# A change to a kernel

A Trainium2 kernel in raw Bass. Each change is traced through the code before it is run; then its result is given, and at the end why.

## The inputs

From the reference program:

~~~python
D_MODEL = 1024
BATCH = 1
SEQ = 1024
DEPTH = 1
D_SSM = 512
SSM_GROUP = 16
N_SSM_GROUPS = D_SSM // SSM_GROUP
SSM_STATE = 64
D_ATTN = D_MODEL - D_SSM
HEAD_DIM = 64
N_Q_HEADS = D_ATTN // HEAD_DIM
N_KV_HEADS = 2
Q_PER_KV = N_Q_HEADS // N_KV_HEADS
KV_DIM = N_KV_HEADS * HEAD_DIM
D_IN = D_SSM + D_ATTN + 2 * KV_DIM
WINDOW = 128
BLOCK = 128
N_BUCKETS = 32
MAX_DISTANCE = 128
D_FF = 2816
CONV_WIDTH = 3
N_MOD = 6
EPS = 1e-6
NEG_INF = -1e30
GRID_W = 64
CTX_LEN = 256
HG_DK = 128
HG_WIDTH = D_MODEL // 2
HG_HEADS = HG_WIDTH // HG_DK
HG_CHUNK = 64
SC_WIDTH = D_MODEL // 4
SC_TAPS = 3
SG_WIDTH = D_MODEL // 4
SG_HEADS = 4
SG_HEAD_DIM = SG_WIDTH // SG_HEADS
SG_CHUNK = 128
MIX_WIDTH = HG_WIDTH + SC_WIDTH + SG_WIDTH
HG_STATE_COLS = 3 * HG_WIDTH
IN_COLS = 5 * HG_WIDTH + 3 * SC_WIDTH + 2 * SG_WIDTH
ALPHA = (2 * DEPTH) ** 0.25
BETA = (8 * DEPTH) ** -0.25
TINY = 1e-30
O_Q = 3 * HG_WIDTH
O_G = 4 * HG_WIDTH
O_SC = 5 * HG_WIDTH
O_SG = O_SC + 3 * SC_WIDTH
def setup_inputs(seed=0):
    out = dict(first_inputs(seed))
    for name, value in second_inputs(seed + 1).items():
        if name != "x":
            out[name + "_2"] = value
    return out
def setup_inputs(seed=0):
    import zlib
    import numpy as np
    out = dict(_drawn_inputs(seed))
    spreads = {}
    factors = {'norm1_w': 3.841,
     'lam_re': 64.0,
     'lam_im': 29.76,
     'log_dt': 35.008,
     'ssm_b_re': 41.672,
     'ssm_b_im': 42.84,
     'ssm_c_re': 43.432,
     'ssm_c_im': 40.272,
     'b_glu': 8.0,
     'q_norm_w': 8.0,
     'k_norm_w': 8.0,
     'sinks': 173.711,
     'out_norm_ssm': 4.94,
     'out_norm_attn': 5.012,
     'norm2_w': 3.887,
     'conv_b': 8.0,
     'ctx_2': 85.911,
     'c_ctx_2': 5.48,
     'hg_norm_g_2': 2.819,
     'sg_ln_g_2': 2.716}
    for name, (base, spread) in spreads.items():
        noise = np.random.default_rng([zlib.crc32(name.encode()), seed]).standard_normal(out[name].shape)
        drawn = base * np.exp(spread * noise) if base else spread * noise
        out[name] = jnp.asarray(drawn.astype(out[name].dtype))
    for name, factor in factors.items():
        out[name] = (out[name] * factor).astype(out[name].dtype)
    return out
~~~

## The kernel

This version passes the check below. Parts that the changes do not touch are left out, as marked.

~~~python
import math
from contextlib import ExitStack
import numpy as np
import concourse.bass as bass
from concourse import mybir
F32 = mybir.dt.float32
BF16 = mybir.dt.bfloat16
I32 = mybir.dt.int32
U32 = mybir.dt.uint32
ALU = mybir.AluOpType
ACT = mybir.ActivationFunctionType
AX = mybir.AxisListType
P = 128
T = 1024
HALF = 512
D = 1024
KD = D // P
EPS = 1e-6
D_SSM, SSM_GROUP, N_GROUPS, SSM_STATE = 512, 16, 32, 64
U_TILES = D_SSM // P
S_TILES = N_GROUPS * SSM_STATE // P
SPU = S_TILES // U_TILES
HEAD_DIM, N_Q, N_KV = 64, 8, 2
D_ATTN = N_Q * HEAD_DIM
A_TILES = D_ATTN // P
KV_DIM = N_KV * HEAD_DIM
D_IN = D_SSM + D_ATTN + 2 * KV_DIM
WINDOW = 128
NB = T // WINDOW
N_BUCKETS, MAX_DISTANCE = 32, 128
NEG_INF = -1e30
D_FF = 2816
FT = D_FF // P
STEP = 8
STEPS = T // STEP
GRID_W = 64
GRID_H = T // GRID_W
CTX = 256
TT = CTX + T
HG_DK, HG_HEADS, HG_WIDTH = 128, 4, 512
SC_WIDTH, SG_WIDTH, SG_HEADS, SG_HD = 256, 256, 4, 64
# ... lines 42 to 48 left out
NCH = TT // CHUNK
# ... lines 50 to 52 left out
    exact = N_BUCKETS // 2
# ... lines 54 to 56 left out
RB = 384
def bucket_selection():
    sel = np.zeros((N_BUCKETS + 1, RB), np.float32)
# ... lines 60 to 80 left out
ARENA = 31400
class Kernel:
    def __init__(self, nc, ins, out, ctx):
        self.nc, self.ins, self.out, self.ctx = nc, ins, out, ctx
# ... lines 85 to 88 left out
        self.ones = self.sb("ones", [P, P])
        self.halves = self.sb("halves", [P, P])
        self.mod1 = self.sb("mod1", [P, 6, KD])
        self.mod2 = self.sb("mod2", [P, 6, KD, 2])
        self.gain = self.sb("gain", [P, 2, KD])
        self.cact = self.sb("cact", [P, 3, KD])
        self.xT = self.sb("xT", [P, KD, T])
        self.hT = self.sb("hT", [P, 2, KD, TT], BF16)
        self.eps = self.sb("eps", [P, 1])
        self.arena = self.sb("arena", [P, ARENA])
        self.sink = self.sb("sink", [P, N_Q])
        self.masks = self.sb("masks", [P, 2, len(LEVELS), P])
# ... lines 101 to 103 left out
        self.ps = ctx.enter_context(nc.psum_tensor("ps", [P, 8, HALF], F32))
        self.x_back, self.x_saved, self.c_in = self.sem("x_back"), self.sem("x_saved"), self.sem("c_in")
# ... lines 106 to 109 left out
    def sem(self, name):
        self.n_sems += 1
        s = self.stage_ctx.enter_context(self.nc.semaphore(f"{name}_{self.n_sems}"))
        self.stage_sems.append(s)
        return s
# ... lines 115 to 125 left out
    def col(self, name, i=0, n=1):
        r = ROW_OF[name] + i
        return self.vec[:, r:r + n]
    def ar(self, at, *shape):
        n = int(np.prod(shape))
        assert at + n <= ARENA, (at, n)
        v = self.arena[:, at:at + n]
        names = "abcd"[:len(shape)]
        if len(shape) == 1:
            return v
        return v.rearrange(f"p ({' '.join(names)}) -> p {' '.join(names)}",
                           **{x: s for x, s in zip(names, shape)})
# ... lines 138 to 147 left out
class WeightStream:
    def __init__(self, k, sources, used, raw_at, split_at, n_k=KD, width=P, n_raw=2, parts=None):
        self.sources, self.used, self.n_k, self.width = sources, used, n_k, width
# ... lines 151 to 157 left out
        self.loaded = [k.sem(f"weights_in{i}") for i in range(n_raw)]
        self.hi_done, self.lo_done = map(k.sem, ("hi_done", "lo_done"))
    def load(self, sp, n):
        r = n % self.n_raw
        if n >= self.n_raw:
            sp.wait_ge(self.lo_done, n - self.n_raw + 1)
        w = self.width // len(self.sources[n])
        for i, piece in enumerate(self.sources[n]):
            sp.dma_start(self.raw[:, r, :, i * w:(i + 1) * w], piece).then_inc(self.loaded[r], 16)
# ... lines 167 to 179 left out
def chained(eng, sem, start=0):
    count = [start]
    def link(instruction):
        count[0] += 1
        instruction.then_inc(sem, 1)
        eng.wait_ge(sem, count[0])
    return link
M_W = N_VT * P + T // P * D
M_BLOCKS = M_W + 2 * KD * D
def stage_load(k):
    nc, ins = k.nc, k.ins
    raw = k.ar(0, N_VT, P)
    x_rows = k.ar(N_VT * P, T // P, D)
    w = k.ar(M_W, 2, KD, D)
    w_src = ins["w_mod"].rearrange("o (k p) (m n) -> m p (o k) n", p=P, m=6)
    w_strips = w.rearrange("p m k (f g r) -> p m k f g r", g=4, r=32)
    blocks = k.ar(M_BLOCKS, 2, KD, 32)
# ... lines 197 to 202 stand in the diff
    mod_rows = [k.ps[:, 2 + m, 0:KD * 32] for m in range(2)]
    def row_view(name, n):
        a = ins[name]
# ... lines 206 to 222 left out
    with nc.Block() as block:
        @block.sync
        def _(sp):
            for t in range(T // P):
                sp.dma_start(x_rows[:, t, :], ins["x"][0, t * P:(t + 1) * P, :]).then_inc(x_in[t // 4], 16)
# ... lines 228 to 233 stand in the diff
            pool.memset(k.ones[:, :], 1.0).then_inc(made, 1)
            pool.memset(k.eps[:, :], EPS).then_inc(made, 1)
            pool.memset(k.halves[:, :], 0.0).then_inc(made, 1)
            pool.wait_ge(made, 4)
            pool.affine_select(out=k.ident[:, :], in_=k.ident[:, :], compare_op=ALU.not_equal, fill=1.0,
                               base=0, pattern=[[-1, P]], channel_multiplier=1).then_inc(made, 1)
            pool.wait_ge(made, 5)
            pool.memset(k.halves[0:64, 0:64], 1.0).then_inc(made, 1)
            pool.memset(k.halves[64:128, 64:128], 1.0).then_inc(made, 1)
        @block.scalar
# ... lines 244 to 254 stand in the diff
            for unit in range(n_units):
                g, f = divmod(unit, KD)
                pe.wait_ge(x_in[g], 16 * 4)
                if unit >= 6:
                    pe.wait_ge(copied, unit - 5)
                for n, t in enumerate(groups[g]):
# ... lines 261 to 272 stand in the diff
                m = i // 4
                pe.wait_ge(w_in[i], 16)
                for kt in range(2 * (i % 4), 2 * (i % 4) + 2):
                    for g in range(4):
                        last = pe.matmul(mod_rows[m][32 * g:32 * g + 1, :], k.cact[:, 0, kt:kt + 1],
# ... lines 278 to 283 stand in the diff
                g, f = divmod(unit, KD)
                dve.wait_ge(turned, unit + 1)
                dve.tensor_copy(k.xT[:, f, g * HALF:(g + 1) * HALF], k.ps[:, 2 + unit % 6, :]).then_inc(copied, 1)
            dve.wait_ge(turned, n_units + 1)
            dve.tensor_copy(k.vec[:, 0:min(N_ROWS, 4 * P)], k.ps[:, 0, 0:min(N_ROWS, 4 * P)]).then_inc(copied, 1)
            dve.tensor_copy(k.vec[:, 4 * P:N_ROWS], k.ps[:, 1, 0:N_ROWS - 4 * P]).then_inc(copied, 1)
            dve.wait_ge(copied, n_units + 2)
# ... lines 291 to 293 left out
            lb = k.col("hg_lb_2", 0, 2 * HG_HEADS)
            dve.tensor_tensor(p_exp, lb, lb, ALU.subtract).then_inc(subtracted, 1)
            dve.wait_ge(exped, 1)
            link(dve.reciprocal(p_sum, p_exp))
# ... lines 298 to 303 stand in the diff
                dve.wait_ge(mod_turned, m + 1)
                dve.tensor_tensor(k.mod1[:, m, :], blocks[:, m, :, 0], k.col("b_mod", m * KD, KD), ALU.add)
class LateModulation:
    def __init__(self, k):
        self.k = k
        w1, w2 = (k.ins[name].rearrange("o (k p) n -> p (o k) n", p=P) for name in ("w_mod", "ada_w_2"))
        self.chunks = [(w1[:, :, c:c + CTX], 1, c // P) for c in range(2 * D, 6 * D, CTX)] + \
                      [(w2[:, :, c:c + CTX], 2, c // P) for c in range(0, 6 * D, CTX)]
        self.w = [scratch_x(k)(2 * i * T, KD, 2, 4, 32) for i in range(3)]
        self.turned = k.ar(L_TURNED, 2, 32)
        self.made, self.taken, self.cleared, self.order = map(k.sem, ("late_made", "late_taken", "late_cleared", "late_order"))
        self.loaded = [k.sem(f"late_loaded{i}") for i in range(3)]
    def rows(self, c):
        return self.k.ps[:, 7 if c < LATE_ATT else 6 + c % 2, 0:CTX // 4]
    def sync(self, sp, chunks):
        for c in chunks:
            if c >= 3:
                sp.wait_ge(self.made, c - 2)
            sp.dma_start(self.w[c % 3].rearrange("p k f g r -> p k (f g r)"), self.chunks[c][0]).then_inc(self.loaded[c % 3], 16)
# ... lines 323 to 326 left out
    def pe(self, pe, chunks):
        for c in chunks:
            _, m, _ = self.chunks[c]
            pe.wait_ge(self.cleared, 1 if c < LATE_ATT else 2)
            pe.wait_ge(self.loaded[c % 3], 16 * (c // 3 + 1))
            same_bank = 1 if c <= LATE_ATT else 2
            if c >= same_bank:
                pe.wait_ge(self.taken, c + 1 - same_bank)
            for kt in range(KD):
                for g in range(4):
                    vectors = self.k.cact[:, 0, kt:kt + 1] if m == 1 else self.k.cact[:, 1:3, kt]
                    last = pe.matmul(self.rows(c)[32 * g:32 * g + m, :], vectors, self.w[c % 3][:, kt, :, g, :],
                                     start=kt == 0, stop=kt == KD - 1, skip_group_check=True)
            last.then_inc(self.made, 1)
# ... lines 341 to 365 left out
class Norm:
    def __init__(self, k, gain_index, src, dst, tiles, width, shift, weight, scale, centre=False, tokens=T, tmp_at=0,
                 split=None, bank=0, sum_banks=None, keep=False, eps=None):
        self.sum_banks = sum_banks or [bank + n for n in range(4)]
        self.k, self.gain_index, self.src, self.dst, self.tiles, self.width = k, gain_index, src, dst, tiles, width
        self.shift, self.weight, self.scale, self.centre, self.split, self.keep = shift, weight, scale, centre, split, keep
        self.halves = [(a, min(a + HALF, tokens)) for a in range(0, tokens, HALF)]
        width_of_half = min(HALF, tokens)
        self.sq = k.ar(tmp_at, 4, width_of_half)
        self.rstd = k.ar(tmp_at + 4 * width_of_half, tokens)
        self.centred_src = src if not centre else (dst or src)
        self.eps = k.eps[:, 0:1] if eps is None else eps
# ... lines 378 to 380 left out
            k.sem, ("sqd", "used", "summed", "normed", "meaned", "centred", "v_ord", "logged", "rooted", "hi_done", "final",
                    "norm_ready"))
    def steps(self, halves=(0, 1)):
        return [(n * self.tiles + t, n, a, b, t) for n, (a, b) in enumerate(self.halves) if n in halves
                for t in range(self.tiles)]
    def sum_bank(self, n):
        a, b = self.halves[n % 2]
        return self.k.ps[:, self.sum_banks[n], 0:b - a]
# ... lines 389 to 406 left out
    def pe_means(self, pe, halves=(0, 1)):
# ... lines 408 to 412 left out
    def pe_sums(self, pe, halves=(0, 1)):
        for n, (a, b) in enumerate(self.halves):
            if n in halves:
                pe.wait_ge(self.used, (n + 1) * self.tiles)
                pe.matmul(self.sum_bank(n), self.k.ones[:, :], self.rstd[:, a:b], start=True, stop=True).then_inc(self.summed, 1)
# ... lines 418 to 422 left out
    def pe(self, pe):
        if self.centre:
            self.pe_means(pe)
        self.pe_sums(pe)
    def act_square(self, act, i, a, b, t):
        if i >= 4:
            act.wait_ge(self.used, i - 3)
        if self.centre:
            act.wait_ge(self.centred, i + 1)
        if self.dst is None and self.split is not None and i == self.tiles:
            act.wait_ge(self.ready, self.tiles)
        act.activation(self.sq[:, i % 4, 0:b - a], self.centred_src(t)[:, a:b], ACT.Square)\
           .then_inc(self.sqd, 1)
    def act_squares(self, act, halves=(0, 1)):
        for i, n, a, b, t in self.steps(halves):
            self.act_square(act, i, a, b, t)
    def act_root(self, act, n, tile_by_tile=False):
        a, b = self.halves[n]
        if tile_by_tile:
            act.wait_ge(self.used, (n + 1) * self.tiles)
        else:
            act.wait_ge(self.summed, n + 1)
        act.activation(self.rstd[:, a:b], self.sum_bank(n), ACT.Ln, bias=self.eps, scale=1.0 / self.width)\
# ... lines 446 to 451 stand in the diff
                continue
            act.wait_ge(self.normed, i + 1)
            dst = self.scaled(i, a, b, t)
            how = dict(func=ACT.Copy) if self.shift is None else dict(func=ACT.Identity, bias=self.shift(t))
            if self.split is not None:
                act.activation(self.split(t, 0)[:, a:b], dst, **how).then_inc(self.hi_done, 1)
            if self.split is None or self.keep:
                act.activation(dst, dst, **how).then_inc(self.final, 1)
    def act_finish(self, act):
        for n in range(len(self.halves)):
            self.act_root(act, n)
        self.act_affine(act)
    def dve_gain(self, dve):
        self.link = link = chained(dve, self.v_ord)
        if self.scale is not None:
            g = self.k.gain[:, self.gain_index, :]
            link(dve.tensor_scalar(g, self.scale[0], 1.0, None, ALU.add))
            if self.scale[1] is not None:
                link(dve.tensor_tensor(g, g, self.scale[1], ALU.mult))
# ... lines 471 to 479 left out
    def dve_stats(self, dve, halves=(0, 1)):
        steps = self.steps(halves)
        lag = 2 if self.centre else 0
        for j in range(len(steps) + lag):
            if self.centre and j < len(steps):
                i, n, a, b, t = steps[j]
                self.dve_centre_tile(dve, i, n, a, b, t)
            if j >= lag:
                i, n, a, b, t = steps[j - lag]
                self.dve_add(dve, i, a, b, t)
    def dve_centre(self, dve):
        self.dve_gain(dve)
        self.dve_stats(dve)
# ... lines 493 to 499 left out
    def dve_split(self, dve, i, n, a, b, t):
# ... lines 501 to 506 left out
        else:
            dve.scalar_tensor_tensor(lo, value, self.shift(t), hi, ALU.add, ALU.subtract).then_inc(self.ready, 1)
    def dve_finish(self, dve, halves=(0, 1), tiles=None):
        steps = [x for x in self.steps(halves) if tiles is None or x[4] in tiles]
        if self.centre:
            dve.wait_ge(self.centred, steps[-1][0] + 1)
        for j in range(len(steps) + 2):
            if j < len(steps):
                self.dve_scale(dve, *steps[j])
            if self.split is not None and j >= 2:
                self.dve_split(dve, *steps[j - 2])
# ... lines 518 to 526 stand in the diff
A_V = A_K + 2 * T
A_BIAS = A_V + NB * KV_DIM
A_ATT = A_BIAS + N_Q * 2 * WINDOW
A_WK = A_ATT
A_STREAM = A_WK + KD * P
A_TAB = A_STREAM + 2 * KD * P + 32
# ... lines 533 to 535 left out
A_H = ARENA - KD * T
L_TURNED = ARENA - CTX // 4
QK_TILES = A_TILES + 1
def stream_units(k, pe, stream, units, rhs, made, read, wait_parts=None):
# ... lines 540 to 581 left out
class SsmParams:
# ... lines 583 to 589 left out
        self.b_bar, self.b_raw = (k.ar(at, 2, S_TILES, SSM_GROUP) for at in (A_BBAR, A_TMP))
        self.tmp = k.ar(A_TMP + 512, 2, S_TILES * SSM_GROUP)
        self.sel, self.ldt = k.ar(A_TMP + 1024, P), k.ar(A_TMP + 1024 + P, S_TILES)
# ... lines 593 to 599 left out
        self.dve, self.link = dve, chained(dve, self.order)
    def product(self, out, a, b, t):
        link, tt = self.link, self.dve.tensor_tensor
# ... lines 603 to 608 left out
    def step_sizes(self, src):
        s, link, ts, tt = self.s, self.link, self.dve.tensor_scalar, self.dve.tensor_tensor
        link(self.dve.tensor_copy(s(self.T1), src))
        exp_steps(self.dve, link, s(self.DT), s(self.T1), s(self.NN), s(self.R))
        link(ts(s(self.LR), self.lam_re, -1e-4, None, ALU.min))
        link(tt(s(self.T1), s(self.DT), s(self.LR), ALU.mult))
        exp_steps(self.dve, link, s(self.MAG), s(self.T1), s(self.NN), s(self.R))
    def angles(self):
        s, link, ts, tt, stt = (self.s, self.link, self.dve.tensor_scalar, self.dve.tensor_tensor,
                                self.dve.scalar_tensor_tensor)
# ... lines 619 to 626 left out
        for dst, first in ((SN, 13), (CS, 14)):
# ... lines 628 to 637 left out
        s, link, tt, power = self.s, self.link, self.dve.tensor_tensor, self.power
# ... lines 639 to 648 left out
    def inputs(self, b_in):
        s, link, ts, tt = self.s, self.link, self.dve.tensor_scalar, self.dve.tensor_tensor
        T1, T2, DEN, FR, FI, AM1, LR = self.T1, self.T2, self.DEN, self.FR, self.FI, self.AM1, self.LR
        aim, lam_im, b_raw, b_bar = self.power[:, 1, 0, :], self.lam_im, self.b_raw, self.b_bar
# ... lines 653 to 676 left out
        link, tt, stt, s = self.link, self.dve.tensor_tensor, self.dve.scalar_tensor_tensor, self.s
# ... lines 678 to 689 left out
    def extend_table(self, i):
        n, tab, shape = 1 << i, self.tab, (P, S_TILES, 1 << i)
        w = self.w[1 + i % 2]
        self.product([tab[:, c, :, n:2 * n] for c in range(2)], [tab[:, c, :, 0:n] for c in range(2)],
                     [x.unsqueeze(2).to_broadcast(shape) for x in w],
                     [self.tab_tmp[:, a, 0:S_TILES * n].rearrange("p (a b) -> p a b", b=n) for a in range(4)])
# ... lines 696 to 702 stand in the diff
    h, xs = k.ar(A_H, KD, T), scratch_x(k)
# ... lines 704 to 711 stand in the diff
    root, var, fix = (xs(2 * T + i * HALF, HALF)[0:64] for i in range(3))
# ... lines 713 to 719 stand in the diff
    rows_dram = k.rows_dram.ap()
    made_q, made_u = k.sem("made_q"), k.sem("made_u")
# ... lines 722 to 734 stand in the diff
            sp.dma_start(table[0:N_BUCKETS, :], ins["rel_bias"]).then_inc(loaded, 16)
            sp.dma_start(sel[0:N_BUCKETS + 1, :], ins["bucket_sel"]).then_inc(loaded, 16)
# ... lines 737 to 763 stand in the diff
            pool.wait_ge(mark_set, 1)
# ... lines 765 to 775 stand in the diff
            pool.affine_select(out=sel_[0:2, :], in_=sel_[0:2, :], compare_op=ALU.is_ge, fill=0.0, base=0,
                               pattern=[[1, P]], channel_multiplier=-64).then_inc(sel_set, 1)
            pool.wait_ge(sel_set, 2)
            pool.affine_select(out=sel_[0:2, :], in_=sel_[0:2, :], compare_op=ALU.is_ge, fill=0.0, base=63,
                               pattern=[[-1, P]], channel_multiplier=64).then_inc(sel_set, 1)
        @block.tensor
        def _(pe):
            def window(n):
                return mark[:, 2 * A_TILES - 2 * n:2 * A_TILES - 2 * n + 32]
            def exact_half(n, p, half):
                for kt in range(KD):
                    if n == 0:
                        pe.wait_ge(norm.final, half * KD + kt + 1)
# ... lines 789 to 797 left out
            def head_sums(n):
                pe.wait_ge(sqd, n + 1)
                for half in range(2):
                    last = pe.matmul(k.ps[32 * half:32 * half + 32, 6, :], window(n),
                                     sq[:, n % 2, half * HALF:(half + 1) * HALF], start=n == 0, stop=n == QK_TILES - 1,
                                     skip_group_check=True)
# ... lines 804 to 815 left out
            def values(i, p, earlier):
                pe.wait_ge(read, earlier)
                for t in range(4):
                    b = 4 * i + t
                    last = split_matmuls(pe, [k.ps[:, 2 * p, t * P:(t + 1) * P]],
                                         lambda s, kt: k.hT[:, s, kt, CTX + b * P:CTX + (b + 1) * P],
                                         lambda s, kt, i: stream.part(U_TILES, s, kt), KD)
                last.then_inc(v_made, 1)
# ... lines 824 to 858 stand in the diff
            exact_unit(4, 1)
            head_sums(2)
            head_sums(3)
# ... lines 862 to 866 left out
            pe.wait_ge(spread_taken, 2)
            roots_to_rows(4, 3)
            pe.wait_ge(read, QK_TILES + 1)
# ... lines 870 to 877 left out
            stream.ready(pe, U_TILES)
            values(0, 1, QK_TILES + 3)
# ... lines 880 to 887 stand in the diff
                if n >= 2:
                    act.wait_ge(summed, n - 1)
                act.activation(sq[:, n % 2, :], qk[n], ACT.Square).then_inc(sqd, 1)
                if n == 1:
                    stream.hi(act, 0)
                    stream.hi(act, 1)
            act.wait_ge(averaged, 1)
            act.activation(root, var, ACT.Ln).then_inc(logged, 1)
            act.wait_ge(logged, 1)
            act.activation(root, root, ACT.Exp, scale=-0.5).then_inc(rooted, 1)
# ... lines 898 to 900 left out
        def _(dve):
# ... lines 902 to 908 left out
                                pair(k, p).rearrange("p (c j) -> p j c", j=STEP)).then_inc(read, 1)
            def scale_rows(i, n, p):
# ... lines 911 to 929 stand in the diff
                if n == 0:
                    params.angles()
                if n == 1:
                    params.powers()
                    stream.lo(dve, 0)
                    stream.lo(dve, 1)
                if n == 2:
# ... lines 937 to 942 stand in the diff
                if n == 4:
                    params.extend_table(4)
            take_steps(0, 2)
            dve.wait_ge(summed, QK_TILES)
            dve.tensor_scalar(var, k.ps[0:64, 6, :], 1.0 / HEAD_DIM, EPS, ALU.mult, ALU.add).then_inc(averaged, 1)
            dve.wait_ge(rooted, 1)
# ... lines 949 to 969 left out
def stage_attention(k):
    nc, ins = k.nc, k.ins
    q, kk, v = k.ar(A_Q, A_TILES, T), k.ar(A_K, 2, T), k.ar(A_V, NB, KV_DIM)
    bias = k.ar(A_BIAS, N_KV, 4, 2 * WINDOW)
# ... lines 974 to 978 left out
    scale = HEAD_DIM ** -0.5
# ... lines 980 to 982 left out
    (scored, scores_read, maxed, exped, summed, turned, turned_read, mixed, mixed_read, v_ord, cleared) = map(
        k.sem, ("scored", "scores_read", "maxed", "exped", "summed", "turned", "turned_read", "mixed", "mixed_read", "v_ord",
                "cleared"))
    def keys(n):
        return (0, WINDOW) if n == 0 else ((n - 1) * WINDOW, 2 * WINDOW)
    with nc.Block() as block:
# ... lines 989 to 1003 left out
        def _(pe):
            def scores(i):
                n, g = units[i]
                k0, nk = keys(n)
                if i >= 2:
                    pe.wait_ge(scores_read, i - 1)
                for t in range(2):
                    for j in range(2):
                        rows = slice(64 * j, 64 * j + 64)
# ... lines 1013 to 1016 left out
            def turn(i):
                nk = keys(units[i][0])[1]
# ... lines 1019 to 1027 left out
            def mix(i):
                n, g = units[i]
                k0, nk = keys(n)
# ... lines 1031 to 1057 left out
        def _(act):
            def exponentials(i):
                nk, small = keys(units[i][0])[1], small_of[:, i % 4]
                act.wait_ge(maxed, i + 1)
                for s in range(4):
                    act.activation(probs[:, i % 2, s, 0:nk], probs[:, i % 2, s, 0:nk], ACT.Exp,
                                   bias=small[:, 1, s:s + 1], accum_out=small[:, 2, s:s + 1])
                act.activation(small[:, 4, :], small[:, 3, :], ACT.Exp).then_inc(exped, 1)
            exponentials(0)
            for i, (n, g) in enumerate(units):
                nk = keys(n)[1]
# ... lines 1069 to 1079 left out
        def _(dve):
            link = chained(dve, v_ord)
            def logits_of(i):
                (n, g), small = units[i], small_of[:, i % 4]
                nk = keys(n)[1]
                x = probs[:, i % 2, :, 0:nk]
                src = k.ps[:, 2 * (i % 2):2 * (i % 2) + 2, :].rearrange("p b (t n) -> p (b t) n", t=2)[:, :, 0:nk]
                sink = k.sink[:, 4 * g:4 * g + 4].rearrange("p (t j) -> p j t", j=2)
                four = lambda x: x.rearrange("p (j t) -> p j t", j=2)
                dve.wait_ge(scored, i + 1)
                if i >= 2:
# ... lines 1091 to 1097 stand in the diff
                dve.tensor_tensor(four(small[:, 3, :]), sink, four(small[:, 0, :]), ALU.subtract)
                link(dve.tensor_scalar(small[:, 1, :], small[:, 0, :], -1.0, None, ALU.mult))
                dve.sem_inc(maxed, 1)
            def shares_of(i):
# ... lines 1102 to 1104 left out
                dve.reciprocal(small[:, 6, :], small[:, 5, :]).then_inc(summed, 1)
# ... lines 1106 to 1139 left out
def stage_ssm(k):
# ... lines 1141 to 1143 left out
    params = SsmParams(k)
# ... lines 1145 to 1165 left out
    half = lambda g: slice(64 * g, 64 * g + 64)
    late_at = lambda q, first, end: range(LATE_ATT + 4 + 5 * q + first, LATE_ATT + 4 + 5 * q + end)
    with nc.Block() as block:
# ... lines 1169 to 1179 left out
        def _(pe):
            def chunk_states(q):
                if q >= 1:
                    pe.wait_ge(rotated, q)
                for c in range(2):
                    for j in range(STEP):
                        for r in range(SPU):
                            rows = slice(H2 * r, H2 * r + H2)
# ... lines 1188 to 1354 left out
    nc, ins = k.nc, k.ins
# ... lines 1356 to 1359 left out
    src = ins["w_glu"].rearrange("o (k p) n -> p (o k) n", p=P)
    stream = WeightStream(k, [[src[:, :, n * P:(n + 1) * P]] for n in range(U_TILES)], made,
                          A_WG + 2 * U_TILES * D_SSM + U_TILES * T, A_WG, n_k=U_TILES)
# ... lines 1363 to 1392 left out
F_S = F_G + FT * T
F_C = F_S + 4 * KD * P
# ... lines 1395 to 1399 left out
        self.src = k.ins[name].rearrange("o (k p) (u n) -> u p (o k) n", p=P, n=P)
        self.raw = k.ar(raw_at, 2, KD, P)
        self.w = k.ar(parts_at, KD * KD * P).bitcast(BF16).rearrange("p (u s k n) -> p u s k n", u=KD, s=2, k=KD)
        self.loaded = [k.sem(f"out_loaded{i}") for i in range(2)]
# ... lines 1404 to 1417 left out
    def unit(self, pe, half, n, before=None):
# ... lines 1419 to 1435 left out
        self.src = k.ins[w_name].rearrange("o (a b p) (m n) -> m b p (o a) n", p=P, b=2, n=P)
        self.loaded, self.hi, self.lo, self.made, self.read = map(
            k.sem, ("down_loaded", "down_hi", "down_lo", "down_made", "down_read"))
# ... lines 1439 to 1454 left out
    def unit(self, pe, u, before=None):
        half = u // KD
# ... lines 1457 to 1463 left out
        half, n = divmod(u, KD)
# ... lines 1465 to 1469 left out
        src = k.ins["w_in_2"].rearrange("o (k p) n -> p (o k) n", p=P)
        self.src = [src[:, :, c:c + P] for c in columns]
# ... lines 1472 to 1475 left out
        self.loaded = [k.sem(f"short_in{n}") for n in range(len(columns))]
        self.hi_done, self.lo_done = map(k.sem, ("short_hi", "short_lo"))
    def load(self, sp, n):
        sp.dma_start(self.raw[n], self.src[n]).then_inc(self.loaded[n], 16)
# ... lines 1480 to 1492 left out
        self.src = k.ins[w_name].rearrange("o (k p) (s j n) -> j s p (o k) n", p=P, s=2, n=P)
        self.loaded, self.hi, self.lo, self.made, self.centre, self.conved, self.acted, self.g_hi, self.done = (
            [k.sem(f"{name}{b}") for b in range(2)] for name in
            ("loaded", "hi", "lo", "made", "centre", "conved", "acted", "g_hi", "done"))
# ... lines 1497 to 1511 left out
    def part(self, pe, b, half, s, before=None):
        return split_matmuls(pe, [self.k.ps[:, 4 * b + 2 * s + half, :]], lambda part, kt: self.w[:, b, s, part, kt, :],
                             lambda part, kt, _: self.k.hT[:, part, kt, half * HALF:(half + 1) * HALF], KD, before=before)
    def pe(self, pe, wait_parts, after_first):
        self.pe_first_half(pe, wait_parts, lambda b, s: after_first() if b == s == 0 else None)
        self.pe_rest(pe, wait_parts)
# ... lines 1518 to 1605 left out
    bias = k.col("conv_b", 0, 2 * FT).rearrange("p (s j) -> p s j", s=2)
# ... lines 1607 to 1611 left out
    v_ord, base, conved = sems
# ... lines 1613 to 1635 left out
    v_ord, base, conved = sems
    out = c[0].rearrange("p (r c) -> p r c", c=GRID_W)
    src = p[0].rearrange("p (r c) -> p r c", c=GRID_W)
# ... lines 1639 to 1666 left out
    nc, ins = k.nc, k.ins
# ... lines 1668 to 1672 left out
    norm = Norm(k, 0, lambda t: k.xT[:, t, :], lambda t: k.ar(0, KD, T)[:, t, :], KD, D,
                shift=lambda t: k.mod1[:, 3, t:t + 1], weight=lambda t: k.gain[:, 0, t:t + 1],
                scale=(k.mod1[:, 4, :], k.col("norm2_w", 0, KD)), tmp_at=F_C, split=lambda t, s: k.hT[:, s, t, 0:T],
                sum_banks=(6, 7))
# ... lines 1677 to 2286 left out
            def squares(h):
                act.wait_ge(o_made, 2 * h + 2)
                act.activation(root, o_ps, ACT.Square).then_inc(sq_done, 1)
# ... lines 2290 to 2771 left out
~~~

## The check

Each version is built for the chip and then run in the instruction-level simulator with its race detector on. The run must end, and the outputs must be finite and agree with the reference within bounds. A version can fail by a data race, a semaphore race, a deadlock, NaN or inf, wrong values, a read of memory that it has not written, or a refusal by the build. The simulator fills memory that was never written with NaN and refuses most reads of bytes that still belong to an earlier tile.

## Change 1, to the kernel above

~~~diff
--- before.py
+++ after.py
@@ -197,6 +197,9 @@
     rows_in, made, turned, copied, silu_c, cleared, mod_made, mod_turned, v_ord, exped, subtracted = map(k.sem, (
         "rows_in", "made", "turned", "copied", "silu_c", "cleared", "mod_made", "mod_turned", "v_ord", "exped", "subtracted"))
     p_exp, p_sum = (k.ar(M_BLOCKS + 2 * KD * 32 + 2 * HG_HEADS * i, 2 * HG_HEADS) for i in range(2))
+    k.norm1 = norm = norm1(k)
+    square_used = k.sem("square_used")
+    k.exact_in = [k.sem(f"exact_in{n}") for n in range(QK_TILES)]
     x_in = [k.sem(f"x_in{g}") for g in range(2)]
     w_in = [k.sem(f"w_in{i}") for i in range(8)]
     n_units = 2 * KD
@@ -228,6 +231,12 @@
             for i in range(8):
                 m, kt = i // 4, 2 * (i % 4)
                 sp.dma_start(w[:, m, kt:kt + 2, :], w_src[m][:, kt:kt + 2, :]).then_inc(w_in[i], 16)
+            sp.wait_ge(turned, n_units + 1)
+            for n in range(QK_TILES):
+                if n == A_TILES:
+                    sp.wait_ge(mod_made, 1)
+                weights, source = exact_weights(k, n)
+                sp.dma_start(weights, source).then_inc(k.exact_in[n], 16)
         @block.gpsimd
         def _(pool):
             pool.memset(k.ident[:, :], 0.0).then_inc(made, 1)
@@ -244,11 +253,20 @@
         def _(act):
             for dst, src in loads:
                 act.dma_start(dst, src).then_inc(rows_in, 16)
+            def squares(first, end):
+                for i, n, a, b, t in norm.steps()[first:end]:
+                    act.wait_ge(copied, i + 1)
+                    if i >= 4:
+                        act.wait_ge(square_used if i < KD + 4 else norm.used, i - 3)
+                    act.activation(norm.sq[:, i % 4, :], k.xT[:, t, a:b], ACT.Square).then_inc(norm.sqd, 1)
+            squares(0, KD)
             act.wait_ge(copied, n_units + 2)
             act.activation(k.cact[:, :, :], k.vec[:, 0:3 * KD].rearrange("p (c f) -> p c f", c=3),
                            ACT.Silu).then_inc(silu_c, 1)
             act.wait_ge(subtracted, 1)
             act.activation(p_exp, p_exp, ACT.Exp).then_inc(exped, 1)
+            squares(KD, 2 * KD)
+            norm.act_roots(act)
         @block.tensor
         def _(pe):
             pe.wait_ge(made, 7)
@@ -261,12 +279,22 @@
                     last = pe.transpose(k.ps[:, 2 + unit % 6, n * P:(n + 1) * P],
                                         x_rows[:, t, f * P:(f + 1) * P], k.ident[:, :])
                 last.then_inc(turned, 1)
+            def square_sums(tiles):
+                for i, n, a, b, t in norm.steps((0,)):
+                    if t in tiles:
+                        pe.wait_ge(norm.sqd, i + 1)
+                        pe.matmul(norm.sum_bank(n), k.ones[:, :], norm.sq[:, i % 4, :], start=t == 0, stop=t == KD - 1,
+                                  skip_group_check=True).then_inc(square_used, 1)
+            pe.wait_ge(copied, n_units - 3)
+            square_sums(range(0, 4))
             pe.wait_ge(rows_in, 16 * len(loads))
             for v in range(N_VT):
                 n = min(P, N_ROWS - v * P)
                 last = pe.transpose(k.ps[:, v // 4, (v % 4) * P:(v % 4) * P + n],
                                     raw[0:n, v, :], k.ident[0:n, 0:n])
             last.then_inc(turned, 1)
+            square_sums(range(4, KD))
+            pe.sem_inc(norm.summed, 1)
             pe.wait_ge(silu_c, 1)
             pe.wait_ge(cleared, 2)
             for i in range(8):
@@ -278,6 +306,8 @@
                                          w_strips[:, m, kt, :, g, :], start=kt == 0, stop=kt == KD - 1, skip_group_check=True)
                 if i % 4 == 3:
                     last.then_inc(mod_made, 1)
+                if i == 5:
+                    norm.pe_sums(pe, (1,))
         @block.vector
         def _(dve):
             for unit in range(n_units):
@@ -298,6 +328,9 @@
             link(dve.tensor_tensor(p_exp, p_exp, p_sum, ALU.mult))
             link(dve.tensor_tensor(k.lower[:, :], p_exp, p_exp, ALU.subtract))
             link(dve.tensor_scalar(k.one_less[:, :], k.lower[:, :], -1.0, 1.0, ALU.mult, ALU.add))
+            dve.wait_ge(norm.summed, 1)
+            dve.sem_inc(norm.used, KD)
+            norm.dve_stats(dve, (1,))
             for m in range(2):
                 dve.wait_ge(mod_made, m + 1)
                 dve.transpose(blocks[:, m].rearrange("p f r -> p (f r)"), mod_rows[m]).then_inc(mod_turned, 1)
@@ -446,6 +479,14 @@
            .then_inc(self.logged, 1)
         act.wait_ge(self.logged, n + 1)
         act.activation(self.rstd[:, a:b], self.rstd[:, a:b], ACT.Exp, scale=-0.5).then_inc(self.rooted, 1)
+    def act_roots(self, act):
+        for n, (a, b) in enumerate(self.halves):
+            act.wait_ge(self.summed, n + 1)
+            act.activation(self.rstd[:, a:b], self.sum_bank(n), ACT.Ln, bias=self.eps, scale=1.0 / self.width)\
+               .then_inc(self.logged, 1)
+        for n, (a, b) in enumerate(self.halves):
+            act.wait_ge(self.logged, n + 1)
+            act.activation(self.rstd[:, a:b], self.rstd[:, a:b], ACT.Exp, scale=-0.5).then_inc(self.rooted, 1)
     def act_affine(self, act, halves=(0, 1), tiles=None):
         for i, n, a, b, t in self.steps(halves):
             if tiles is not None and t not in tiles:
@@ -518,9 +559,15 @@
     def wait_parts(self, pe, half, t):
         pe.wait_ge(self.ready, half * self.tiles + t + 1)
 def norm1(k):
-    return Norm(k, 0, lambda t: k.xT[:, t, :], lambda t: k.ar(A_H, KD, T)[:, t, :], KD, D,
-               shift=lambda t: k.mod1[:, 0, t:t + 1], weight=lambda t: k.gain[:, 0, t:t + 1],
-               scale=(k.mod1[:, 1, :], k.col("norm1_w", 0, KD)), tmp_at=A_Q, keep=True, split=lambda t, s: k.hT[:, s, t, CTX:TT])
+    norm = Norm(k, 0, lambda t: k.xT[:, t, :], lambda t: k.ar(A_H, KD, T)[:, t, :], KD, D,
+                shift=lambda t: k.mod1[:, 0, t:t + 1], weight=lambda t: k.gain[:, 0, t:t + 1],
+                scale=(k.mod1[:, 1, :], k.col("norm1_w", 0, KD)), tmp_at=M_BLOCKS + 2 * KD * 32 + 4 * HG_HEADS, keep=True,
+                split=lambda t, s: k.hT[:, s, t, CTX:TT], sum_banks=(6, 7))
+    norm.rstd = k.masks[:, :, :, :].rearrange("p a b c -> p (a b c)")[:, 0:T]
+    return norm
+def exact_weights(k, n):
+    weights = k.ar(A_U, A_TILES, KD, P)[:, n] if n < A_TILES else k.ar(A_WK, KD, P)
+    return weights, k.ins["w_in"].rearrange("o (k p) n -> p (o k) n", p=P)[:, :, D_SSM + n * P:D_SSM + (n + 1) * P]
 A_U = 0
 A_Q = A_U + U_TILES * T
 A_K = A_Q + A_TILES * T
@@ -696,7 +743,7 @@
         if 2 * n < STEPS:
             self.square(3 + i)
 def stage_project(k):
-    norm = norm1(k)
+    norm = k.norm1
     nc, ins = k.nc, k.ins
     u, q, kk = k.ar(A_U, U_TILES, T), k.ar(A_Q, A_TILES, T), k.ar(A_K, 2, T)
     v = k.ar(A_V, NB, KV_DIM)
@@ -704,8 +751,7 @@
     params = SsmParams(k)
     w_src = ins["w_in"].rearrange("o (k p) n -> p (o k) n", p=P)
     k_at = D_SSM + D_ATTN
-    exact = [k.ar(A_U, A_TILES, KD, P)[:, n] for n in range(A_TILES)] + [k.ar(A_WK, KD, P)]
-    exact_src = [w_src[:, :, D_SSM + n * P:D_SSM + (n + 1) * P] for n in range(QK_TILES)]
+    exact = [exact_weights(k, n)[0] for n in range(QK_TILES)]
     qk = [q[:, n, :] for n in range(A_TILES)] + [kk[:, 0, :]]
     qk_weight = ["q_norm_w"] * A_TILES + ["k_norm_w"]
     sq = xs(0, 2, T)
@@ -713,7 +759,6 @@
     bias = k.ar(A_BIAS, N_Q, 2 * WINDOW)
     table, sel, rows = k.ar(A_TAB, N_Q), k.ar(A_TAB + 8, RB), k.ar(A_TAB + 8 + RB, RB)
     sink_row = k.ar(A_TAB + 8 + 2 * RB, N_Q)
-    mirrored, flip = k.ar(A_TAB + 16 + 2 * RB, N_Q, 2 * WINDOW), k.ar(A_TAB + 16 + 2 * RB + N_Q * 2 * WINDOW, P)
     mark = k.ar(A_TMP + 1168, 2 * QK_TILES + 32)
     unmark = k.ar(A_V, QK_TILES * P)[0:64]
     k.rows_dram = nc.dram_tensor("bias_rows", (N_Q, RB), F32)
@@ -722,13 +767,13 @@
     stream = WeightStream(k, [[w_src[:, :, n * P:(n + 1) * P]] for n in range(U_TILES)] + [[w_src[:, :, k_at + KV_DIM:D_IN]]],
                           made_u, A_STREAM, None,
                           parts=k.hT[:, :, :, 0:CTX].rearrange("p s k (r n) -> p r s k n", r=2))
-    (loaded, ones_set, bias_made, copied, stored, flip_set, fetched, biased, mark_set, unmark_made, unmark_taken, ldt_in,
+    (loaded, ones_set, bias_made, copied, stored, fetched, mark_set, unmark_made, unmark_taken, ldt_in,
      sel_set, spread, spread_taken, b_in, read, sqd, summed, averaged, logged, rooted, v_ord, root_ready, spread_back, scaled,
      swapped, v_made) = map(k.sem, (
-         "loaded", "ones_set", "bias_made", "copied", "stored", "flip_set", "fetched", "biased", "mark_set", "unmark_made",
+         "loaded", "ones_set", "bias_made", "copied", "stored", "fetched", "mark_set", "unmark_made",
          "unmark_taken", "ldt_in", "sel_set", "spread", "spread_taken", "b_in", "read", "sqd", "summed", "averaged", "logged",
          "rooted", "v_ord", "root_ready", "spread_back", "scaled", "swapped", "v_made"))
-    exact_in = [k.sem(f"exact_in{n}") for n in range(QK_TILES)]
+    exact_in = k.exact_in
     with nc.Block() as block:
         @block.sync
         def _(sp):
@@ -737,27 +782,28 @@
             sp.dma_start(sink_row[0:1, :], ins["sinks"]).then_inc(loaded, 16)
             sp.dma_start(params.ldt[0:2, :], ins["log_dt"].rearrange("o (t k) -> (o k) t", k=2),
                          allow_slow_non_contiguous=True).then_inc(ldt_in, 16)
+            sp.dma_start(k.x_kept, k.xT[:, :, :]).then_inc(k.x_saved, 16)
+            for c, name in enumerate(("ssm_b_re", "ssm_b_im")):
+                for g in range(2):
+                    sp.dma_start(params.b_raw[64 * g:64 * g + 64, c],
+                                 ins[name].rearrange("o (t k) p h -> (o k) p t h", k=2)[g]).then_inc(b_in, 16)
+            stream.load(sp, 0)
+            stream.load(sp, 1)
             sp.wait_ge(copied, 1)
             sp.dma_start(rows_dram, rows[0:N_Q, :]).then_inc(stored, 16)
             sp.wait_ge(stored, 16)
             for g in range(N_KV):
                 for j in range(2):
                     for t in range(2):
-                        window = bass.AP(k.rows_dram, (4 * g + 2 * t + j) * RB, [[1, P], [1, 2 * WINDOW]])
-                        sp.dma_start(mirrored[:, 4 * g + 2 * j + t, :], window).then_inc(fetched, 16)
-            for n in range(QK_TILES):
-                sp.dma_start(exact[n], exact_src[n]).then_inc(exact_in[n], 16)
-            sp.dma_start(k.x_kept, k.xT[:, :, :]).then_inc(k.x_saved, 16)
-            for c, name in enumerate(("ssm_b_re", "ssm_b_im")):
-                for g in range(2):
-                    sp.dma_start(params.b_raw[64 * g:64 * g + 64, c],
-                                 ins[name].rearrange("o (t k) p h -> (o k) p t h", k=2)[g]).then_inc(b_in, 16)
-            for n in range(U_TILES + 1):
+                        window = bass.AP(k.rows_dram, (4 * g + 2 * t + j) * RB + 1, [[1, P], [1, 2 * WINDOW]])
+                        sp.dma_start(bias[:, 4 * g + 2 * j + t, :], window).then_inc(fetched, 16)
+            for n in range(2, U_TILES + 1):
                 stream.load(sp, n)
             sp.wait_ge(scaled, 1)
             sp.dma_start(kk[64:128, 1, :], kk[0:64, 0, :]).then_inc(swapped, 16)
             sp.dma_start(kk[0:64, 1, :], kk[64:128, 0, :]).then_inc(swapped, 16)
             sp.wait_ge(swapped, 32)
+            sp.wait_ge(fetched, 16 * N_Q)
         @block.gpsimd
         def _(pool):
             pool.memset(mark, 0.0).then_inc(mark_set, 1)
@@ -765,11 +811,6 @@
             pool.memset(mark[0:64, 2 * A_TILES:2 * A_TILES + 1], 1.0).then_inc(mark_set, 1)
             pool.memset(mark[64:128, 2 * A_TILES + 1:2 * A_TILES + 2], 1.0).then_inc(mark_set, 1)
             pool.wait_ge(mark_set, 3)
-            pool.memset(flip, 0.0).then_inc(flip_set, 1)
-            pool.wait_ge(flip_set, 1)
-            pool.affine_select(out=flip, in_=flip, compare_op=ALU.not_equal, fill=1.0, base=1 - P,
-                               pattern=[[1, P]], channel_multiplier=1).then_inc(flip_set, 1)
-            pool.wait_ge(flip_set, 2)
             sel_ = params.sel
             pool.memset(sel_[:, :], 1.0).then_inc(sel_set, 1)
             pool.wait_ge(sel_set, 1)
@@ -824,35 +865,31 @@
             pe.wait_ge(mark_set, 3)
             for n in range(QK_TILES):
                 for half in range(2):
-                    last = pe.matmul(k.ps[32 * half:32 * half + 32, 2 + n // 4, (n % 4) * P:(n % 4 + 1) * P], window(n),
+                    last = pe.matmul(k.ps[32 * half:32 * half + 32, 6 + n // 4, (n % 4) * P:(n % 4 + 1) * P], window(n),
                                      k.ident[:, :], start=True, stop=True, skip_group_check=True)
             last.then_inc(unmark_made, 1)
-            pe.wait_ge(loaded, 48)
-            pe.wait_ge(ones_set, 1)
-            pe.matmul(k.ps[0:N_Q, 6, 0:RB], table[0:N_BUCKETS + 1, :], sel[0:N_BUCKETS + 1, :],
-                      start=True, stop=True).then_inc(bias_made, 1)
-            pe.matmul(k.ps[:, 7, 0:N_Q], k.ones[0:1, :], sink_row[0:1, :], start=True, stop=True).then_inc(bias_made, 1)
-            norm.pe(pe)
-            pe.wait_ge(ldt_in, 16)
-            pe.wait_ge(sel_set, 3)
-            pe.wait_ge(spread_taken, 1)
-            pe.matmul(k.ps[:, 7, N_Q:N_Q + S_TILES], params.sel[0:2, :], params.ldt[0:2, :], start=True, stop=True,
-                      skip_group_check=True).then_inc(spread, 1)
-            pe.wait_ge(flip_set, 2)
-            pe.wait_ge(unmark_taken, 1)
-            pe.wait_ge(fetched, 16 * N_Q)
-            for n in range(4):
-                last = pe.matmul(k.ps[:, 2 + n, :], flip, mirrored[:, 2 * n:2 * n + 2, :].rearrange("p a b -> p (a b)"),
-                                 start=True, stop=True)
-            last.then_inc(bias_made, 1)
+            def small_products():
+                pe.wait_ge(loaded, 48)
+                pe.wait_ge(ones_set, 1)
+                pe.matmul(k.ps[0:N_Q, 7, P:P + RB], table[0:N_BUCKETS + 1, :], sel[0:N_BUCKETS + 1, :],
+                          start=True, stop=True, skip_group_check=True).then_inc(bias_made, 1)
+                pe.matmul(k.ps[:, 5, 0:N_Q], k.ones[0:1, :], sink_row[0:1, :], start=True, stop=True,
+                          skip_group_check=True).then_inc(bias_made, 1)
+                pe.wait_ge(ldt_in, 16)
+                pe.wait_ge(sel_set, 3)
+                pe.matmul(k.ps[:, 5, N_Q:N_Q + S_TILES], params.sel[0:2, :], params.ldt[0:2, :], start=True, stop=True,
+                          skip_group_check=True).then_inc(spread, 1)
             for half in range(2):
                 for n in range(3):
                     if half == 0:
                         pe.wait_ge(exact_in[n], 16)
-                        if n == 1:
-                            pe.wait_ge(biased, 1)
+                    if (half, n) == (1, 2):
+                        pe.wait_ge(spread_taken, 2)
                     exact_half(n, n, half)
+                    if (half, n) == (0, 0):
+                        small_products()
             pe.wait_ge(copied, 1)
+            pe.wait_ge(unmark_taken, 1)
             head_sums(0)
             exact_unit(3, 0)
             head_sums(1)
@@ -880,8 +917,7 @@
             values(1, 0, QK_TILES + 4)
         @block.scalar
         def _(act):
-            norm.act_squares(act)
-            norm.act_finish(act)
+            norm.act_affine(act)
             act.wait_ge(k.x_saved, 16)
             for n in range(QK_TILES):
                 act.wait_ge(read, n + 1)
@@ -911,19 +947,16 @@
                 dve.wait_ge(spread_back, i + 1)
                 dve.scalar_tensor_tensor(qk[n], qk[n], k.col(qk_weight[n]), pair(k, p), ALU.mult, ALU.mult).then_inc(scaled, 1)
             dve.memset(table[N_BUCKETS:N_BUCKETS + 1, :], 1.0).then_inc(ones_set, 1)
-            norm.dve_centre(dve)
+            norm.dve_gain(dve)
+            norm.dve_finish(dve)
             dve.wait_ge(unmark_made, 1)
-            dve.tensor_copy(unmark, k.ps[0:64, 2:4, :].rearrange("p b n -> p (b n)")[:, 0:QK_TILES * P]).then_inc(unmark_taken, 1)
-            dve.wait_ge(bias_made, 1)
-            dve.tensor_copy(rows[0:N_Q, :], k.ps[0:N_Q, 6, 0:RB]).then_inc(copied, 1)
             dve.wait_ge(bias_made, 2)
-            dve.tensor_copy(k.sink[:, :], k.ps[:, 7, 0:N_Q]).then_inc(spread_taken, 1)
-            dve.wait_ge(bias_made, 3)
-            dve.tensor_copy(bias.rearrange("p a b -> p (a b)"), k.ps[:, 2:6, :].rearrange("p b n -> p (b n)")).then_inc(biased, 1)
-            norm.dve_finish(dve)
             dve.wait_ge(spread, 1)
-            params.step_sizes(k.ps[:, 7, N_Q:N_Q + S_TILES])
+            dve.tensor_copy(rows[0:N_Q, :], k.ps[0:N_Q, 7, P:P + RB][:, ::-1]).then_inc(copied, 1)
+            dve.tensor_copy(k.sink[:, :], k.ps[:, 5, 0:N_Q]).then_inc(spread_taken, 1)
+            params.step_sizes(k.ps[:, 5, N_Q:N_Q + S_TILES])
             dve.sem_inc(spread_taken, 1)
+            dve.tensor_copy(unmark, k.ps[0:64, 6:8, :].rearrange("p b n -> p (b n)")[:, 0:QK_TILES * P]).then_inc(unmark_taken, 1)
             for n in range(QK_TILES):
                 dve.wait_ge(made_q, n + 1)
                 take(n, qk[n])
@@ -937,6 +970,7 @@
                     params.inputs(b_in)
                 if n == 3:
                     dve.wait_ge(k.x_saved, 16)
+                    dve.wait_ge(stored, 16)
                     params.start_table()
                     for i in range(4):
                         params.extend_table(i)
@@ -1091,7 +1125,7 @@
                     dve.wait_ge(turned, 2 * (i - 1))
                 if i >= 4:
                     dve.wait_ge(mixed, i - 3)
-                link(dve.scalar_tensor_tensor(x, src, scale, bias[:, g, :, 2 * WINDOW - nk:2 * WINDOW], ALU.mult, ALU.add))
+                link(dve.scalar_tensor_tensor(x, src, scale, bias[:, g, :, 0:nk][:, :, ::-1], ALU.mult, ALU.add))
                 dve.sem_inc(scores_read, 1)
                 link(dve.tensor_reduce(small[:, 0, :], x, AX.X, ALU.max))
                 link(dve.tensor_tensor(four(small[:, 0, :]), four(small[:, 0, :]), sink, ALU.max))
~~~

### Trace

1. The hunks, in the diff's order.
 - `stage_load` setup: builds `norm1` early, `square_used` and `exact_in`.
 - SP: five exact-weight DMAs after `turned` 17; the fifth also waits for `mod_made` 1.
 - ACT: 16 squares and `act_roots`.
 - PE: `square_sums` into bank 6, a `sem_inc` on `summed`, `pe_sums(pe, (1,))` at i = 5.
 - DVE: adds KD to `used`, then the half-1 statistics.
 - `act_roots`: both Ln, then both Exp.
 - `norm1`: new `tmp_at`, sum banks 6 and 7, `rstd` in `k.masks`; `exact_weights` is new.
 - `stage_project`: mirror and flip go; the bias is fetched straight from reversed rows; small products use banks 5 and 7, unmark banks 6 and 7; SP loads are reordered.
 - Attention: the bias is read backwards.

2. Is `tmp_at` free? `p_exp` and `p_sum` start at `M_BLOCKS + 2 * KD * 32`, two of 8 columns, so they end at +16 = `4 * HG_HEADS`, where `sq` starts. `N_ROWS` exceeds 512. Printed code uses two banks of vectors, so `N_VT` is 5 to 8 and `tmp_at` at most 26128. With 2048 for `sq` and the 1024 of the replaced `rstd`, the end is at most 29200, below 31400.

3. Is bank 6 free for the sums? Units use bank 2 + unit % 6, so bank 6 belongs to units 4 and 10, bank 7 to 5 and 11. `pe.wait_ge(copied, n_units - 3)` means copied ≥ 13, past unit 11. The later vector transposes go to banks 0 and 1, and the modulation rows to 2 and 3, so the open accumulation group in bank 6 is undisturbed. Only t == 0 starts it.

4. Semaphores in the square ring. ACT i = 0..3 waits only for copied. i = 4 waits `square_used` 1, i = 7 waits 4; PE's first four sums supply these. i = 8 waits 5, i = 11 waits 8, supplied by the second four. i = 12 switches to `norm.used` ≥ 9: KD from the `sem_inc`, plus DVE's half-1 additions. i = 15 wants 12. The four slots are therefore released by the engine that read them.

5. Is `pe.sem_inc(norm.summed, 1)` a completion signal? The Trainium skill's PSUM page says a sequencer instruction's increment can fire while an earlier matmul is in flight, and PE does not wait for `square_used` here. Readers: DVE, on seeing summed 1, only increments `used` and then reads half-1 squares under `sqd`. ACT reads bank 6 in `act_roots`, but by then it has passed `square_used` ≥ 8 at i = 11, and that increment is attached to the last sum. The early signal exposes nothing.

6. Does the stage hang? PE needs sqd 4, then rows, then raises `turned` to 17; DVE copies the vectors; ACT, having finished eight squares, does Silu and Exp. PE's second sums need sqd 8, which needs `square_used` 4 only. DVE gets `exped`, then `summed`, and performs half 1 before waiting for `mod_made`. PE at i = 5 waits for used 16, which those additions provide without `mod_made`. ACT's Ln of half 1 then gets summed 2. No cycle. `dve_add` is left out; that it does without the `self.link` set by `dve_gain` cannot be read here.

7. Are `eps` and `ones` ready? PE waits `made` 7, all seven pool increments. ACT's read of `k.eps` follows through turned and copied. `rstd` needs 1024 columns of `k.masks`; the length of `LEVELS` is not printed. No printed instruction writes masks in these two stages.

8. What do the early weights overwrite? n = 0..3 fill columns 0 to 4096, over `raw` and part of `x_rows`; both are last read by PE transposes finished at turned 17. n = 4: A_Q 4096, A_K 8192, A_V 10240, A_BIAS 11264, A_WK 13312 to 14336. The first half of `w` runs from M_W (8832 to 9216) for 8192 columns, so it contains this range. `mod_made` 1 comes after i = 3, the last matmul of m = 0. PE in project waits on `exact_in[n]` for n < 3 in print; the wait for 3 and 4 is in lines left out. Whether `k.sem` semaphores are cleared between stages is also in lines left out; `x_saved`, made in the constructor, is likewise used in project.

9. Small products. Unmark puts n = 0..3 in bank 6 and n = 4 in bank 7 columns 0..127; the table product takes columns 128..511 of bank 7. `start=True` clears bits, and the skill's PSUM page says data stays, so unmark remains readable. Bank 5 holds the sink in 0..7 and the step sizes in 8..23. DVE waits for unmark_made 1, bias_made 2 and spread 1 before any read, and PE's next printed writes go to other banks. Pair 2, half 1 needs bank 5: `(half, n) == (1, 2)` waits `spread_taken` 2, which follows the linked copy in `step_sizes`. `head_sums(0)` on bank 6 follows `unmark_taken`.

10. Removed waits: `biased`, `flip_set`, and PE's `fetched` went with the flip matmuls and banks 2 to 5. The replacement, `sp.wait_ge(fetched, 16 * N_Q)` = 128, matches eight DMAs and closes before attention. `stored` is now awaited by DVE before the table overwrites scratch. SP loads issued before `copied` need only free destinations: the stream's raw area runs 14336 to 16384, below A_TAB 16416. A_TMP's value is left out, so `b_raw` cannot be placed absolutely, but it takes 512 columns from A_TMP and `sel` starts at A_TMP + 1024, so these two are apart.

11. Does DVE block? `dve_finish` needs ACT's affine, which needs `normed`; neither waits for `small_products`, and PE's first `exact_half` waits only on `final`, behind `exact_in[0]`. `rooted` was raised in the earlier stage.

12. Bias arithmetic. Old: orig[127 − p + c]. New rows hold orig[383 − x]; the window from +1 gives orig[382 − p − c], with largest x = 1 + 127 + 255 = 383, inside RB. Read backwards with nk = 256: c = 255 − j gives orig[127 − p + j]. With nk = 128: c = 127 − j gives orig[255 − p + j], the old columns 128 on. Equal in both cases. The reversed PSUM read is 4-byte and steps −1, still an element step along the partition.

13. No fault stands in the printed lines. The riskiest new access is ACT's read of bank 6 after an unattached `summed` increment, closed by `square_used` 8 at i = 11. What remains uncertain is unprinted: `dve_add`, semaphore lifetime, A_TMP and `LEVELS`. The forecast is a pass.

Verdict before the run: it passes the check (chance of passing: 77 in 100).

### Result

The version passed the check. It also gave the right result on a Trainium2 chip.

## Why change 1 passed

A near version failed with a semaphore race:

~~~text
SemaphoreRace: Activation (I-153) waits for semaphore $123 used_24 >= 7, which can be met by PE (I-290) (incremented it to 7) and also by DVE (I-422) (incremented it to 10): on hardware the wait may pass after either.
~~~

From that version to this one:

~~~diff
--- before.py
+++ after.py
@@ -199,4 +199,5 @@
     p_exp, p_sum = (k.ar(M_BLOCKS + 2 * KD * 32 + 2 * HG_HEADS * i, 2 * HG_HEADS) for i in range(2))
     k.norm1 = norm = norm1(k)
+    square_used = k.sem("square_used")
     k.exact_in = [k.sem(f"exact_in{n}") for n in range(QK_TILES)]
     x_in = [k.sem(f"x_in{g}") for g in range(2)]
@@ -256,5 +257,7 @@
                 for i, n, a, b, t in norm.steps()[first:end]:
                     act.wait_ge(copied, i + 1)
-                    norm.act_square(act, i, a, b, t)
+                    if i >= 4:
+                        act.wait_ge(square_used if i < KD + 4 else norm.used, i - 3)
+                    act.activation(norm.sq[:, i % 4, :], k.xT[:, t, a:b], ACT.Square).then_inc(norm.sqd, 1)
             squares(0, KD)
             act.wait_ge(copied, n_units + 2)
@@ -282,5 +285,5 @@
                         pe.wait_ge(norm.sqd, i + 1)
                         pe.matmul(norm.sum_bank(n), k.ones[:, :], norm.sq[:, i % 4, :], start=t == 0, stop=t == KD - 1,
-                                  skip_group_check=True).then_inc(norm.used, 1)
+                                  skip_group_check=True).then_inc(square_used, 1)
             pe.wait_ge(copied, n_units - 3)
             square_sums(range(0, 4))
@@ -327,4 +330,5 @@
             link(dve.tensor_scalar(k.one_less[:, :], k.lower[:, :], -1.0, 1.0, ALU.mult, ALU.add))
             dve.wait_ge(norm.summed, 1)
+            dve.sem_inc(norm.used, KD)
             norm.dve_stats(dve, (1,))
             for m in range(2):
@@ -967,4 +971,5 @@
                 if n == 3:
                     dve.wait_ge(k.x_saved, 16)
+                    dve.wait_ge(stored, 16)
                     params.start_table()
                     for i in range(4):
~~~

The delicate place is the four-slot ring `norm.sq`, whose slots are read by PE for half 0 and by DVE for half 1. In the near version both engines incremented `norm.used`: PE after each half-0 sum, DVE after each half-1 addition. The message names `used_24 >= 7`, which fits i = 10, since the wait is for i − 3. PE's I-290 brings the count to 7 and DVE's I-422 to 10, and either may satisfy the wait.

The printed wait that should keep DVE's additions behind PE's sums is `dve.wait_ge(norm.summed, 1)`. That count comes from `pe.sem_inc(norm.summed, 1)`, which by the Trainium skill's PSUM page can fire while earlier matmuls are in flight. So DVE's increments were not ordered after PE's seventh. At i = 10 the slot is 2, which tile 6's sum reads; an overwrite there is likely the harm, not run.

This version gives each engine its own count. PE increments `square_used`, awaited for i = 4..11 (values 1 to 8). DVE alone increments `norm.used`, first with `dve.sem_inc(norm.used, KD)`, so i = 12..15 wait for 9 to 12 and `norm.pe_sums(pe, (1,))` still meets 16. The deciding rule, that one wait must not be satisfiable by either of two unordered increments of different engines, comes from the message.

The trace in hindsight. Step 4 decided it: it recounts both semaphores correctly (1 to 8 from PE, 9 to 12 from DVE) and sees each slot released by its reader. It does not ask whether one shared semaphore could be met by two engines, the danger the near run shows, so the reason is only part of the cause. Step 5 rightly notes that `summed` is no completion signal.

Step 7 is false in "No printed instruction writes masks in these two stages": `norm.rstd` is `k.masks`, and `act_roots` writes `self.rstd[:, a:b]`.

Steps 6, 8, 9, 10 and 11 rest partly on left-out lines. The pass settles, for this run, the doubts about `dve_add`, semaphore lifetime, A_TMP and `LEVELS`.

To carry over. When slots of a ring are released by different engines in different phases, check that each increment a wait does not count is ordered after that wait or after the increments it counts, as it is when one engine alone makes them in order, and that a bare `sem_inc` on PE is not relied on to order one engine's increments after another's.
